# A change to a kernel

A Trainium2 kernel in Tile for eight cores. Each change is traced through the code before it is run; then its result is given, and at the end why.

## The inputs

From the reference program:

~~~python
D_MODEL = 1024
BATCH = 1
SEQ = 2048
DEPTH = 1
CHUNK = 64
Q_BLOCK = 128
EPS = 1e-6
MASK_VALUE = -1e30
MIN_FORGET = 1e-6
D_MIX = D_MODEL
S5_WIDTH = D_MIX // 4
DIFF_WIDTH = 3 * D_MIX // 8
HGRN_WIDTH = D_MIX - S5_WIDTH - DIFF_WIDTH
S5_GROUP = 16
S5_GROUPS = S5_WIDTH // S5_GROUP
S5_STATE = 64
S5_DT_MIN = 1e-3
S5_DT_MAX = 1e-1
DIFF_HEADS = 6
DIFF_VDIM = DIFF_WIDTH // DIFF_HEADS
DIFF_QKDIM = DIFF_VDIM // 2
HGRN_HEADS = 6
HGRN_DIM = HGRN_WIDTH // HGRN_HEADS
D_FF = 2816
CONV_WIDTH = 3
IN_SIZES = (S5_WIDTH,
            DIFF_WIDTH, DIFF_WIDTH, DIFF_WIDTH,
            HGRN_WIDTH, HGRN_WIDTH, HGRN_WIDTH, HGRN_WIDTH)
D_IN = sum(IN_SIZES)
kernel_name = "hybrid_s5_diffattn_hgrn2_convffn"
_first_inputs = setup_float32
_narrow_inputs = setup_float32
~~~

## The kernel

This version passes the check below. Parts that the changes do not touch are left out, as marked.

~~~python
import math
import ml_dtypes
import numpy as np
from concourse import mybir
import concourse.bass as bass
BF = mybir.dt.bfloat16
F32 = mybir.dt.float32
I32 = mybir.dt.int32
U16 = mybir.dt.uint16
ACT = mybir.ActivationFunctionType
ALU = mybir.AluOpType
AX = mybir.AxisListType
NC = 8
D = 1024
EPS = 1e-6
H = 6
C_U, C_Q, C_K, C_V = 0, 256, 640, 1024
C_HQ, C_HF, C_HI, C_HG = 1408, 1792, 2176, 2560
KW = H * 256
VW = H * 65
VX = 2 * VW + H
NT = 22
SLOPES = [2.0 ** (-8.0 * (i + 1) / H) for i in range(H)]
LEVELS = [64, 32, 16, 8]
def bf16(v):
    import struct
    u = struct.unpack("<I", struct.pack("<f", v))[0]
# ... lines 28 to 34 stand in the diff
    p = np.arange(128)
    rm = np.zeros((NC, 128, 512), np.float32)
    f32c = np.zeros((NC, 128, 16), np.float32)
    mk = np.zeros((NC, 128, H, 128), np.float32)
    qtab = np.zeros((NC, 1, KW), np.float32)
    for c in range(NC):
        q = p % 64
        i = 8 * q + c
        j = np.arange(512)
        R = np.maximum(j[None, :] - i[:, None], 0).astype(np.float64)
        R += np.where(j[None, :] >= 64 * (q[:, None] // 8) + 64, 1e30, 0.0)
        rm[c] = R
        iq = 8 * np.arange(16) + c
        dist = np.maximum(p[:, None] - iq[None, :], 0)
        vis = (p[:, None] < 64) | (np.arange(16)[None, :] >= 8)
# ... lines 50 to 55 stand in the diff
        f32c[c, :, 0:8] = (np.arange(8) < c)[None, :]
        f32c[c, :, 8:16] = 1.0 - f32c[c, :, 0:8]
    kaug = np.ones((6, NC, H, 256), np.float32)
    t = np.arange(256)
    for c in range(NC):
        jhi, jlo = 256 * c + 128 * (t // 128), t % 128
        for rr, v in enumerate((jhi, jlo, jhi, jlo)):
            kaug[rr, c] = v
    bfs = np.zeros((128, TBW + 768), np.float32)
    bfs[:, 0:128] = np.eye(128)
    t = np.arange(128)
    for li, hf in enumerate(LEVELS):
        m = (t[None, :] // hf == p[:, None] // hf + 1) & ((p[:, None] // hf) % 2 == 0)
        bfs[:, 128 + 128 * li:256 + 128 * li] = m
    bfs[:, 640:768] = M29 * ((t[None, :] // 8 == p[:, None] // 8) & (t[None, :] >= p[:, None]))
    z = np.zeros((H, 4, 32))
    for h in range(H):
# ... lines 73 to 76 left out
        for b in (32, 96):
            bfs[b:b + 2, 768 + h] = s1
            bfs[b + 2:b + 4, 768 + h] = s2
    bfs[:, ZO:ZO + 768] = z.reshape(1, -1)
    bfs[:, 1286:1292] = bfs[:, 768:774]
    bfs[[36, 100], 1286:1292] = 0.0
    for c in range(2):
        b = 64 * c
        bfs[b:b + 32, 774 + b:774 + b + 64] = 1.0
        bfs[b:b + 32, 902 + b + 36] = 1.0
# ... lines 87 to 92 stand in the diff
    ax = ("core_a", "core_b", "hbm")
    return {
        "s5_lambda_re": (None, ax, None),
        "s5_lambda_im": (None, ax, None),
        "s5_log_step": (None, ax),
        "s5_b_re": (None, ax, None, None),
        "s5_b_im": (None, ax, None, None),
        "s5_c_re": (None, ax, None, None),
        "s5_c_im": (None, ax, None, None),
    }
def kernel(tc, ins, outs):
    nc = tc.nc
    V, A, G, T, S = nc.vector, nc.scalar, nc.gpsimd, nc.tensor, nc.sync
    groups = [list(range(NC))]
# ... lines 107 to 112 left out
    with es:
        cst = es.enter_context(tc.sbuf_pool(name="cst", bufs=1))
        ps1 = es.enter_context(tc.psum_pool(name="ps1", bufs=2))
        ps2 = es.enter_context(tc.psum_pool(name="ps2", bufs=2))
        ps3 = es.enter_context(tc.psum_pool(name="ps3", bufs=2))
        mid = es.enter_context(tc.sbuf_pool(name="mid", bufs=1))
        sm = es.enter_context(tc.sbuf_pool(name="sm", bufs=2))
        def p1(name, shape, dt=F32):
            return ps1.tile(shape, dt, name=name, tag="p1")
        def p2(name, shape, dt=F32):
            return ps2.tile(shape, dt, name=name, tag="p2")
        def p3(name, shape, dt=F32):
            return ps3.tile(shape, dt, name=name, tag="p3")
# ... lines 126 to 142 left out
        atp = atx.enter_context(tc.sbuf_pool(name="atp", bufs=2, side="right"))
        pin = ExitStack()
        wip = pin.enter_context(tc.sbuf_pool(name="wip", bufs=1, side="right"))
        hgt = pin.enter_context(tc.sbuf_pool(name="hgt", bufs=1, side="right"))
        xs = wip.tile([128, 2, D], BF, name="xs", tag="xs")
        tbf = cst.tile([128, TBW], BF, name="tbf")
# ... lines 149 to 152 left out
        def wtile(src, pool=None, after=None):
            t = (pool or wst).tile([128, 8, 256], BF, name="w", tag="w")
            if after is not None:
                G.tensor_copy(t[:, 0, 0:2], after)
            S.dma_start(out=t[:], in_=src)
            return t
        wi = {}
        def load_wi(j):
            n = min(256, 2944 - 256 * j)
            t = wst.tile([128, 8, 256], BF, name="w", tag="w")
            S.dma_start(out=t[:, :, 0:n], in_=w_in[0, :, 256 * j:256 * j + n].rearrange("(k p) f -> p k f", p=128))
            wi[j] = t
        for g in range(2):
            (S if g == 0 else A).dma_start(out=xc[:, g], in_=x[0, bass.ds(pid * 256 + g * 128, 128), :])
        S.dma_start(out=tbf[:], in_=bfd[:, 0:TBW])
        A.dma_start(out=rows1[0:8, :], in_=ins["norm_mix_g"][0, :].rearrange("(a b) -> a b", b=128))
# ... lines 169 to 171 left out
        A.dma_start(out=xs[:], in_=xv[bass.ds(pid, 1), :, :].rearrange("o (g p) d -> p (o g) d", p=128))
        for j in (1, 7, 8, 6, 10, 11, 9, 0):
            load_wi(j)
        sK = wip.tile([128, KW], BF, name="sK")
        sV = wip.tile([128, VX], BF, name="sV")
# ... lines 177 to 180 left out
                (V if b == 32 else G).memset(kK[b:b + 32, r:r + 2].rearrange("p r f -> p (r f)").bitcast(F32), 0.0)
        for b in (32, 96):
            G.dma_start(out=kK[b:b + 6].rearrange("p r f -> p (r f)"), in_=kaugd[:, :])
        G.dma_start(out=tf32[:], in_=f32d[bass.ds(pid, 1), :, :].rearrange("o p f -> p (o f)"))
        ident = tbf[:, 0:128]
        hm = tbf[:, 128:768].rearrange("p (l t) -> p l t", t=128)
        E1 = tbf[:, 774:902]
        Eq = tbf[:, 902:1030]
# ... lines 189 to 194 stand in the diff
        mnot = tf32[:, 8:16]
        kvv = wip.tile([128, KN], F32, name="kvv")
        G.iota(kvv[:, 0:5], [[1, 5]], base=0, channel_multiplier=0, allow_small_or_imprecise_dtypes=True)
        G.iota(kvv[:, 5:69], [[4, 64]], base=4, channel_multiplier=0, allow_small_or_imprecise_dtypes=True)
        ABx = wip.tile([128, 2, 4, 32], BF, name="ABx")
        CAx = wip.tile([128, 2, 8, 32], BF, name="CAx")
        G.memset(ABx[:], 0.0)
        G.memset(CAx[:], 0.0)
        s5p = wip.tile([128, 3], BF, name="s5p")
# ... lines 204 to 207 left out
        braw = wip.tile([128, 2, 16], BF, name="braw")
        craw = wip.tile([32, 2, 64], BF, name="craw")
# ... lines 210 to 219 left out
        T.transpose(pt[:, 0:8], rows1[0:8, :], ident[0:8, 0:8])
# ... lines 221 to 225 left out
        def rms_scale(dst, ss, n, width):
            V.tensor_scalar(ss, ss, 1.0 / width, EPS, op0=ALU.mult, op1=ALU.add)
            G.tensor_tensor(dst, ss, mhalf[:, 0:n], op=ALU.pow)
        epsc = cst.tile([128, 1], F32, name="epsc")
        V.memset(epsc[:], EPS)
        def rms_act(dst, ss, width):
            A.activation(ss, ss, ACT.Ln, scale=1.0 / width, bias=epsc[:])
            A.activation(dst, ss, ACT.Exp, scale=-0.5)
        def norm_transpose(xt, gcol, dst, pool):
            ss = sm.tile([128, 2], F32, name="ss")
            rr = sm.tile([128, 2], F32, name="rr")
            for g in range(2):
                scr = p2("scr", [128, D])
                A.activation(scr[:], xt[:, g, :], ACT.Square, accum_out=ss[:, g:g + 1])
                rms_act(rr[:, g:g + 1], ss[:, g:g + 1], D)
            xnt = pool.tile([128, 2, D], BF, name="xnt", tag="xnt", bufs=1)
            for g in range(2):
                V.tensor_scalar(xnt[:, g, :], xt[:, g, :], rr[:, g:g + 1], None, op0=ALU.mult)
                tp = p1("tp", [128, 8, 128], BF)
                for k in range(8):
                    T.transpose(tp[:, k], xnt[:, g, k * 128:(k + 1) * 128], ident)
                V.tensor_tensor(dst(g), tp[:], gcol.unsqueeze(2).to_broadcast([128, 8, 128]), op=ALU.mult)
        hT = wip.tile([128, 8, 256], BF, name="hT")
        hsT = wip.tile([128, 8, 256], BF, name="hsT", tag="hsT")
        norm_transpose(xc, gmix, lambda g: hT[:, :, g * 128:(g + 1) * 128], wip)
        def proj_fm(col, src, n=256):
            j, o = col // 256, col % 256
            p = p1("pf", [128, 256])
            for k in range(8):
                T.matmul(p[:], lhsT=wi[j][:, k, o:o + 128], rhs=src[:, k, :], start=(k == 0), stop=(k == 7))
            return p
        def proj_tm(col, g, src, n=384):
            p = p1("ptm", [128, n])
            c0 = col
            while c0 < col + n:
                j, o = c0 // 256, c0 % 256
                m = min(256 - o, col + n - c0)
                for k in range(8):
                    T.matmul(p[:, c0 - col:c0 - col + m], lhsT=src[:, k, g * 128:(g + 1) * 128], rhs=wi[j][:, k, o:o + m],
# ... lines 265 to 267 left out
        for b in (32, 96):
            V.memset(sK[b:b + 32].bitcast(F32), 0.0)
        V.memset(sV[:, 0:2 * VW].rearrange("p (a e) -> p a e", e=65)[:, :, 64:65], 1.0)
        Qa = kvp.tile([128, H, 256], BF, name="Qa")
        for b in (32, 96):
            V.tensor_copy(Qa[b:b + 32], qs0[b:b + 32, :].unsqueeze(2).to_broadcast([32, H, 256]))
            A.dma_start(out=Qa[b + 5:b + 6].rearrange("p h t -> p (h t)"), in_=qtd[bass.ds(pid, 1), :, :].rearrange("o p f -> (o p) f"))
        for i in range(3):
            p = proj_fm(C_K + 128 * i, hT)
            for r in range(4):
                h, c = (4 * i + r) // 2, r % 2
                eng = V.tensor_copy if r < 2 else A.copy
                eng(sK[64 * c:64 * c + 32, h * 256:(h + 1) * 256], p[32 * r:32 * r + 32, :])
        for g in range(2):
            p = proj_tm(C_V, g, hT)
            V.tensor_copy(sV[:, g * VW:(g + 1) * VW].rearrange("p (h e) -> p h e", e=65)[:, :, 0:64],
                          p[:].rearrange("p (h e) -> p h e", e=64))
        sq = hgt.tile([128, KW], BF, name="sqk", tag="dl", bufs=2)
# ... lines 286 to 294 left out
        with tc.collective(replica_groups=groups, shared_outs=[kK[:], kV[:]], sems=1) as cc:
            (r_,) = cc.sems
            for c in range(2):
                cc.remote_dma_broadcast_einops(kK[64 * c:64 * c + 32], sK[64 * c:64 * c + 32], remote_sem=r_, repeat="R p f -> S p R f")
            cc.remote_dma_broadcast_einops(kV[:], sV[:], remote_sem=r_, repeat="R p f -> S p R f")
            cc.wait_inc(r_, 48, acquire=[kK[:], kV[:]])
        G.dma_start(out=rows1d[:], in_=ins["s5_d"][0, :].rearrange("(a b) -> a b", b=128))
        G.dma_start(out=rows2[0:8, :], in_=ins["norm_ffn_g"][0, :].rearrange("(a b) -> a b", b=128))
        G.dma_start(out=rows2[8:30, :], in_=ins["conv_b"][0, :].rearrange("(a b) -> a b", b=128))
        G.dma_start(out=rows2[30:96, :], in_=ins["conv_w"][0, :, :].rearrange("w (a b) -> (w a) b", b=128))
        for i, nm in enumerate(("diff_lambda_q1", "diff_lambda_k1", "diff_lambda_q2", "diff_lambda_k2")):
            G.dma_start(out=lamv[:, i], in_=ins[nm][0, :].partition_broadcast(128))
        G.dma_start(out=sublng[:], in_=ins["diff_subln_g"][0, :].partition_broadcast(128))
        G.dma_start(out=hnorm[:], in_=ins["hgrn_norm_g"][0, :].partition_broadcast(128))
# ... lines 309 to 326 left out
        def w1(name, shape, dt=F32):
            return wip.tile(shape, dt, name=name)
# ... lines 329 to 360 left out
        sq = hgt.tile([128, KW], BF, name="sqq", tag="dl", bufs=2)
        qn = wip.tile([128, KW], BF, name="qn", tag="xnt")
        A.activation(sq[:], Qa[:].rearrange("p h t -> p (h t)"), ACT.Square)
        tiny = cst.tile([128, 1], F32, name="tiny")
        V.memset(tiny[:], 1e-30)
        pk1 = p2("pk1", [128, 1024])
        pk2 = p2("pk2", [128, 512])
        for n in range(3):
            T.matmul(pk1[:, n * 512:(n + 1) * 512] if n < 2 else pk2[:], lhsT=Eq, rhs=sq[:, n * 512:(n + 1) * 512], start=True, stop=True)
        for n in range(3):
            qnf = hgt.tile([128, 512], F32, name="qnf", tag="dl", bufs=2)
            A.activation(qnf[:], pk1[:, n * 512:(n + 1) * 512] if n < 2 else pk2[:], ACT.Ln, bias=tiny[:])
            A.activation(qn[:, n * 512:(n + 1) * 512], qnf[:], ACT.Exp, scale=0.5)
        pw = w1("pw", [128, 2, 6])
        for a, b, o in ((0, 5, 0), (68, 69, 5)):
            tt(pw[:, :, o:o + b - a], ph[:, :, a:b], mg[:, a:b].unsqueeze(1).to_broadcast([128, 2, b - a]), ALU.mult)
# ... lines 377 to 382 left out
        tt(den, den, t1_, ALU.add)
        V.reciprocal(den, den)
        V.tensor_scalar(nre, pw[:, 0, 1:2], -1.0, None, op0=ALU.add)
        tt(cre, nre, lre, ALU.mult)
        tt(t1_, pw[:, 1, 1:2], lim, ALU.mult)
        tt(cre, cre, t1_, ALU.add)
# ... lines 389 to 391 left out
        tt(cim, cim, t1_, ALU.subtract)
        tt(cim, cim, den, ALU.mult)
        def cmul(ore, oim, are, aim, bre, bim, t):
            V.tensor_tensor(ore, are, bre, op=ALU.mult)
            V.tensor_tensor(t, aim, bim, op=ALU.mult)
            V.tensor_tensor(ore, ore, t, op=ALU.subtract)
            V.tensor_tensor(oim, are, bim, op=ALU.mult)
            V.tensor_tensor(t, aim, bre, op=ALU.mult)
            V.tensor_tensor(oim, oim, t, op=ALU.add)
        Bb = w1("Bb", [128, 2, 16])
        tb = w1("tb", [128, 16])
        cmul(Bb[:, 0], Bb[:, 1], cre.to_broadcast([128, 16]), cim.to_broadcast([128, 16]), braw[:, 0], braw[:, 1], tb[:])
        Cc = w1("Cc", [128, 2, 16])
        p = p2("ct", [64, 2, 32], BF)
        for i in range(2):
            T.transpose(p[:, i], craw[:, i], ident[0:32, 0:32])
# ... lines 408 to 412 left out
        for K_, O_, src_ in ((4, AB, Bb), (5, CA, Cc)):
            s4 = [128, K_, 16]
            cmul(O_[:, 0], O_[:, 1], pw[:, 0, 0:K_].unsqueeze(2).to_broadcast(s4), pw[:, 1, 0:K_].unsqueeze(2).to_broadcast(s4),
                 src_[:, 0].unsqueeze(1).to_broadcast(s4), src_[:, 1].unsqueeze(1).to_broadcast(s4), tc5[:, 0:K_])
        for e in range(2):
            pp = slice(64 * e, 64 * e + 64)
            cc_ = slice(16 * e, 16 * e + 16)
# ... lines 420 to 423 left out
        p = p2("wbt", [128, 2, 128], BF)
        for i in range(2):
            T.transpose(p[:, i], ABx[:, i].rearrange("p k c -> p (k c)"), ident)
        V.tensor_copy(s5s[:, 0:256], p[:].rearrange("p i n -> p (i n)"))
        p = p2("tpt", [128, 128])
# ... lines 429 to 433 left out
        with tc.collective(replica_groups=groups, shared_outs=[s5sa[:], s5ta[:]], sems=1) as cc:
            (r_,) = cc.sems
            cc.remote_dma_broadcast_einops(s5sa[:], s5s[:], remote_sem=r_, repeat="R p f -> S p R f")
            cc.remote_dma_broadcast_einops(s5ta[:], s5t[:], remote_sem=r_, repeat="R p f -> S p R f")
            cc.wait_inc(r_, 32, acquire=[s5sa[:], s5ta[:]])
        def maxpass(h, Rm, Qbd, Z):
            mx = sm.tile([128, 4], F32, name="mx")
            Cht = wip.tile([128, 1024], F32, name="Ch", tag="xs")
            Ch = Cht[:, 0:512]
            G.tensor_scalar(Ch, Rm[:, 0:512], -2.0 * SLOPES[h], None, op0=ALU.mult)
            mp = sm.tile([128, 4, 2], F32, name="mp")
            for u in (3, 2, 1, 0):
                for b0 in range(0, u + 1, 2):
                    nbk = min(2, u + 1 - b0)
# ... lines 448 to 454 stand in the diff
                        V.tensor_reduce(mp[:, u, 0:1] if b0 == 0 else mp[:, u, 1:2], p[:, 0:512 * npl], axis=AX.X, op=ALU.max)
                    if u == 3 and b0 == 2:
                        V.tensor_tensor(mp[:, u, 0:1], mp[:, u, 0:1], mp[:, u, 1:2], op=ALU.max)
                    if npl < nbk:
                        V.tensor_tensor_reduce(p[:, 512 * npl:512 * nbk], p[:, 512 * npl:512 * nbk], Ch, 1.0,
                                               -3e38 if u == 0 else mp[:, u, 0:1], op0=ALU.add, op1=ALU.max,
                                               accum_out=mx[:, u:u + 1])
            V.tensor_scalar(mx[:], mx[:], -1.0, None, op0=ALU.mult)
            V.tensor_copy(Z[:, h, :, 4], mx[:])
            V.tensor_tensor(Z[:, h, :, 5], mx[:], Z[:, h, :, 4], op=ALU.subtract)
            p = p2("ra", [128, 2, 512])
            for c in range(2):
                for u in range(4):
                    T.matmul(p[64 * c + 32:64 * c + 64, c, u * 64:(u + 1) * 64], lhsT=Z[64 * c:64 * c + 64, h, u],
                             rhs=ident[64 * c:64 * c + 64, 64 * c:64 * c + 64], start=True, stop=True)
            for c in range(2):
                b = 64 * c + 32
                V.tensor_copy(Qa[b:b + 32, h, :], p[b:b + 32, c, 0:256])
        kmx = sm.tile([128, H], F32, name="kmx")
        V.tensor_reduce(kmx[:], kV[:, :, KMC:KMC + H].rearrange("p r h -> p h r"), axis=AX.X, op=ALU.max)
        V.tensor_scalar(kmx[:], kmx[:], 0.25, None, op0=ALU.mult)
        half = cst.tile([128, H], F32, name="half")
        V.memset(half[:], 0.5)
        G.tensor_tensor(kmx[:], kmx[:], half[:], op=ALU.pow)
        pk = wip.tile([128, H, 256], BF, name="pk", tag="hsT")
        for r in range(NC):
            V.tensor_tensor(pk[:, :, 32 * r:32 * r + 32], Qa[:, :, 32 * r:32 * r + 32],
                            kK[:, r].rearrange("p (h a s) -> p h a s", h=H, s=8)[:, :, :, bass.ds(pid, 1)].rearrange("p h a o -> p h (a o)"), op=ALU.mult)
        uq = wip.tile([128, H, 256], BF, name="uq", tag="xs")
        V.tensor_tensor(uq[:], qn[:].rearrange("p (h t) -> p h t", h=H), kmx[:].unsqueeze(2).to_broadcast([128, H, 256]), op=ALU.mult)
        pkf = pk[:].rearrange("p h t -> p (h t)")
        uqf = uq[:].rearrange("p h t -> p (h t)")
        Qaf = Qa[:].rearrange("p h t -> p (h t)")
        pk1 = p2("pk1", [128, 1024])
        pk2 = p2("pk2", [128, 512])
        gp = sm.tile([128, 4], F32, name="gp")
# ... lines 491 to 494 left out
        for o_, a, b in ((pk1[:], 0, 1024), (pk2[:], 1024, 1536)):
            for c in range(2):
                q32 = slice(64 * c + 32, 64 * c + 64)
                V.scalar_tensor_tensor(Qaf[q32, a:b], uqf[q32, a:b], -1.0, o_[q32, :], op0=ALU.mult, op1=ALU.add)
            V.tensor_tensor_reduce(o_, uqf[:, a:b], o_, 1.0, 0.0, op0=ALU.add, op1=ALU.max,
                                   accum_out=gp[:, a // 1024:a // 1024 + 1])
        V.tensor_tensor(gp[:, 2:3], gp[:, 0:1], gp[:, 1:2], op=ALU.max)
        fl = sm.tile([128, 1], BF, name="fl")
        V.tensor_scalar(fl[:], gp[:, 2:3], 66.0, None, op0=ALU.is_gt)
        onec = cst.tile([128, 1], BF, name="onec")
        V.memset(onec[:], 1.0)
        pfl = p2("pfl", [1, 1])
        T.matmul(pfl[:], lhsT=fl[:], rhs=onec[:], start=True, stop=True)
        fli = sm.tile([1, 1], I32, name="fli")
        V.tensor_copy(fli[:], pfl[:])
        def kblk(c, h, j):
            return kK[64 * c:64 * c + 64, j // 2, h * 256 + (j % 2) * 128:h * 256 + (j % 2) * 128 + 128]
# ... lines 512 to 540 stand in the diff
            p = proj_fm(C_HF + 128 * i, hT)
            V.tensor_scalar(ff[:, i], p[:], -40.0, None, op0=ALU.max)
        A.activation(ff[:], ff[:], ACT.Exp, scale=-1.0)
        V.tensor_scalar(ff[:], ff[:], 999999.0, None, op0=ALU.min)
        lf = hgt.tile([128, 3, 256], F32, name="lf", tag="dl", bufs=2)
        A.activation(lf[:], ff[:], ACT.Ln, bias=1.0)
        fo = hgt.tile([128, 768], BF, name="fo", tag="el", bufs=2)
        A.activation(fo[:], lf[:].rearrange("p i t -> p (i t)"), ACT.Exp, scale=-1.0)
        G.tensor_tensor(kk[:].rearrange("p i t -> p (i t)"), ff[:].rearrange("p i t -> p (i t)"), fo[:], op=ALU.mult)
        bb = hgt.tile([128, 3, 256], F32, name="bb")
        ones = cst.tile([128, 1], F32, name="ones")
        V.memset(ones[:], 1.0)
        for i in range(3):
            V.tensor_tensor_scan(bb[:, i], ones[:].to_broadcast([128, 256]), lf[:, i], 0.0, op0=ALU.mult, op1=ALU.subtract)
        for i in range(3):
            p = proj_fm(C_HQ + 128 * i, hT)
            V.tensor_scalar(qq[:, i], p[:], -40.0, None, op0=ALU.max)
# ... lines 558 to 560 left out
        for src in (qq, sg):
            sf_ = src[:].rearrange("p a b -> p (a b)")
            e1 = hgt.tile([128, 768], BF, name="e1", tag="el", bufs=2)
            e2 = hgt.tile([128, 768], F32, name="e2", tag="dl", bufs=2)
            e3 = hgt.tile([128, 768], BF, name="e3", tag="el", bufs=2)
            A.activation(e1[:], sf_, ACT.Exp, scale=-1.0)
            A.activation(e2[:], e1[:], ACT.Ln, bias=1.0)
            A.activation(e3[:], e2[:], ACT.Exp, scale=-1.0)
            V.tensor_tensor(sf_, sf_, e3[:], op=ALU.mult)
        G.tensor_tensor(sg[:].rearrange("p g (h e) -> p (g h) e", e=64), sg[:].rearrange("p g (h e) -> p (g h) e", e=64),
                        hnorm[:].unsqueeze(1).to_broadcast([128, 12, 64]), op=ALU.mult)
# ... lines 572 to 578 left out
        STW = 3 * 64 + 3 + 16
        st = hgp.tile([128, STW], F32, name="st")
        sta = hgp.tile([128, NC, STW], F32, name="sta")
        A.activation(st[:, 192:195], bb[:, :, 255], ACT.Exp)
        bbf = bb[:].rearrange("p i t -> p (i t)")
        kkf = kk[:].rearrange("p i t -> p (i t)")
        qqf = qq[:].rearrange("p i t -> p (i t)")
# ... lines 586 to 589 left out
        def scores(lh, rh, li):
            for e in range(2):
                hp = slice(64 * e, 64 * e + 64)
                for i0, ni in ((0, 2), (2, 1)):
                    p = p1("hs", [128, 4, 128])
                    for i in range(i0, i0 + ni):
                        for g in range(2):
                            ts_ = slice(g * 128, (g + 1) * 128)
                            T.matmul(p[:, (i - i0) * 2 + g], lhsT=lh[hp, i, ts_], rhs=rh[hp, i, ts_], start=True, stop=True)
                    o_ = SM[:, e, i0:i0 + ni].rearrange("p i g t -> p (i g) t")
                    m_ = hm[:, li].unsqueeze(1).to_broadcast([128, 2 * ni, 128])
# ... lines 601 to 604 left out
        dl = hgt.tile([128, 768], F32, name="dl", tag="dl", bufs=2)
        bv = bbf.rearrange("p (n b) -> p n b", b=8)
        G.tensor_tensor(dl[:].rearrange("p (n b) -> p n b", b=8), bv, bv[:, :, 3:4].to_broadcast([128, 96, 8]), op=ALU.subtract)
        XD = hgt.tile([128, 3, 256], BF, name="XD", tag="X", bufs=2)
        XQ = hgt.tile([128, 3, 256], BF, name="XQ", tag="X", bufs=2)
        el = hgt.tile([128, 768], BF, name="el", tag="el", bufs=2)
        A.activation(el[:], dl[:], ACT.Exp, bias=m20[:])
        V.tensor_tensor(XQ[:].rearrange("p i t -> p (i t)"), el[:], qqf, op=ALU.mult)
        el = hgt.tile([128, 768], BF, name="el", tag="el", bufs=2)
        A.activation(el[:], dl[:], ACT.Exp, scale=-1.0)
# ... lines 615 to 617 left out
        el = hgt.tile([128, 768], BF, name="el", tag="el", bufs=2)
        A.activation(el[:], bbf, ACT.Exp)
        V.tensor_tensor(qe[:].rearrange("p i t -> p (i t)"), el[:], qqf, op=ALU.mult)
        ke = hgt.tile([128, 3, 256], BF, name="ke", tag="X", bufs=2)
        el = hgt.tile([128, 768], BF, name="el", tag="el", bufs=2)
        for i in range(3):
            A.activation(el[:, i * 256:(i + 1) * 256], bb[:, i], ACT.Exp, scale=-1.0, bias=bb[:, i, 255:256])
        V.tensor_tensor(ke[:].rearrange("p i t -> p (i t)"), el[:], kkf, op=ALU.mult)
        keT = hgt.tile([128, 2, 384], BF, name="keT", tag="el", bufs=2)
        for g in range(2):
            p = p1("ket", [128, 384], BF)
            for i in range(3):
                T.transpose(p[:, i * 128:(i + 1) * 128], ke[:, i, g * 128:(g + 1) * 128], ident)
# ... lines 631 to 666 left out
        with tc.collective(replica_groups=groups, shared_outs=[sta[:]], sems=1) as cc:
            (r_,) = cc.sems
            cc.remote_dma_broadcast_einops(sta[:], st[:], remote_sem=r_, repeat="R p f -> S p R f")
            cc.wait_inc(r_, 16, acquire=[sta[:]])
        for li, hf in enumerate([128] + LEVELS):
# ... lines 672 to 675 left out
            X = hgt.tile([128, 3, 256], BF, name="X", tag="X", bufs=2)
# ... lines 677 to 707 left out
        S.dma_start(out=wglu[:], in_=ins["s5_w_glu"][0].rearrange("(k p) f -> p k f", p=128))
        def wff_src(i):
            nm = ("w_up", "w_gate")[i % 2]
            return ins[nm][0, :, (i // 2) * 256:(i // 2 + 1) * 256].rearrange("(k p) f -> p k f", p=128)
        wfs = [wtile(wff_src(i)) for i in range(5)]
        post = hgs.enter_context(tc.sbuf_pool(name="hgo", bufs=1))
        sub8 = cst.tile([128, 64], F32, name="sub8")
        V.tensor_scalar(sub8[:], sublng[:], 0.8, None, op0=ALU.mult)
        mixT = atp.tile([128, 8, 256], BF, name="mixT", bufs=1)
        lam = cst.tile([128, 8], F32, name="lam")
# ... lines 718 to 743 left out
        def hgrn_out(sbd):
            Yc = post.tile([128, 2, 384], F32, name="Yc", tag="D")
            for i in range(3):
                for g in range(2):
                    p = pa("ho", [128, 128])
                    T.matmul(p[:], lhsT=qe[:, i, g * 128:(g + 1) * 128], rhs=sbd[:, i], start=True, stop=False)
                    for e in range(2):
                        vs = slice(i * 128 + e * 64, i * 128 + e * 64 + 64)
# ... lines 752 to 754 left out
                    A.copy(Yc[:, g, i * 128:(i + 1) * 128], p[:])
            sqc = post.tile([128, 2, 384], F32, name="sqc", tag="B")
            ssx = post.tile([128, 12], F32, name="ssx")
            rrx = post.tile([128, 12], F32, name="rrx")
            V.tensor_tensor(sqc[:], Yc[:], Yc[:], op=ALU.mult)
            V.tensor_reduce(ssx[:], sqc[:].rearrange("p g (h e) -> p (g h) e", e=64), axis=AX.X, op=ALU.add)
            rms_act(rrx[:], ssx[:], 64)
            V.tensor_tensor(Yc[:].rearrange("p g (h e) -> p (g h) e", e=64), Yc[:].rearrange("p g (h e) -> p (g h) e", e=64),
                            rrx[:].unsqueeze(2).to_broadcast([128, 12, 64]), op=ALU.mult)
# ... lines 764 to 766 left out
        def hgrn_fin(ycb):
            for g in range(2):
                p = p1("yct", [128, 3, 128], BF)
                for i in range(3):
                    T.transpose(p[:, i], ycb[:, g, i * 128:(i + 1) * 128], ident)
                A.copy(mixT[:, 5:8, g * 128:(g + 1) * 128], p[:])
        def s5_carry(stm):
# ... lines 774 to 777 left out
            mlr = mless.unsqueeze(2).to_broadcast([128, 8, 8])
            are, aim = (s5ta[:, :, 129 + i].unsqueeze(1).to_broadcast([128, 8, 8]) for i in range(2))
            G.tensor_tensor(M[:, :, 0, 0], are, mlr, op=ALU.mult)
            G.tensor_tensor(M[:, :, 0, 0], M[:, :, 0, 0], mnot.unsqueeze(2).to_broadcast([128, 8, 8]), op=ALU.add)
# ... lines 782 to 785 left out
            for r in range(1, NC - 1):
                V.tensor_tensor(xn2[:], M[:, r], xin[:].unsqueeze(2).to_broadcast([128, 2, 2, 8]), op=ALU.mult)
                V.tensor_tensor(xin[:], xn2[:, 0], xn2[:, 1], op=ALU.add)
                V.tensor_tensor(xin[:], xin[:], stm[:, r].rearrange("p (i q) -> p i q", i=2), op=ALU.add)
# ... lines 790 to 792 left out
            for i in range(2):
                V.tensor_tensor(xt8[:], s5ta[:, :, 128], xin[:, i], op=ALU.mult)
                V.tensor_tensor(zin[:, i, :, 0], zin[:, i, :, 0], xt8[:], op=ALU.add)
                V.tensor_tensor_scan(zz[:, i].rearrange("p q j -> p (q j)"), r4[:].rearrange("p q j -> p (q j)"),
                                     zin[:, i].rearrange("p q j -> p (q j)"), 0.0, op0=ALU.mult, op1=ALU.add)
# ... lines 798 to 802 left out
            V.tensor_tensor(XP[:, 0, :, 1:64], zin[:, 0, :, 0:63], zt[:, 0, :, 0:63], op=ALU.subtract)
            V.tensor_tensor(XP[:, 1, :, 1:64], zin[:, 1, :, 0:63], zt[:, 1, :, 0:63], op=ALU.add)
            return XP, zt
        def sigm(o, a):
            A.activation(o, a, ACT.Exp, scale=-1.0)
            A.activation(o, o, ACT.Ln, bias=1.0)
            A.activation(o, o, ACT.Exp, scale=-1.0)
        def s5_out(XP, zt):
# ... lines 811 to 822 left out
            for f in range(2):
                V.scalar_tensor_tensor(ysf[:, f], uT[:, f], pc1[:, 8 + f:9 + f], py[:, f], op0=ALU.mult, op1=ALU.add)
            y2 = post.tile([128, 2, 256], F32, name="y2")
            A.activation(y2[:], ysf, ACT.Square)
            V.tensor_scalar(y2[:], y2[:], 0.0713548162726, 1.59576912161, op0=ALU.mult, op1=ALU.add)
# ... lines 828 to 830 left out
            V.tensor_tensor(zg[:], y2[:], ysf, op=ALU.mult)
            return zg
        def s5_fin(zg):
            for m in range(2):
                p = p1("glu", [128, 256])
                for k in range(2):
                    T.matmul(p[:], lhsT=wglu[:, k, m * 128:(m + 1) * 128], rhs=zg[:, k], start=(k == 0), stop=(k == 1))
                t = sm.tile([128, 256], F32, name="tg")
# ... lines 839 to 849 stand in the diff
            if h == 2:
                ycb_ = hgrn_out(sbd_)
            if h == 3:
                hgrn_fin(ycb_)
                zg_ = s5_out(*xp_)
            if h == 4:
                s5_fin(zg_)
                hgs.close()
                xmp = es.enter_context(tc.sbuf_pool(name="xmp", bufs=1))
                gfin = xmp.tile([128, D], BF, name="gfin")
# ... lines 860 to 938 stand in the diff
            for n in range(2):
                for k in (0, 1, 5, 6, 7, 2, 3, 4):
                    T.matmul(p[:, n * 512:(n + 1) * 512], lhsT=mixT[:, k, g * 128:(g + 1) * 128],
                             rhs=wof[k // 2][:, k % 2, n * 512:(n + 1) * 512], start=(k == 0), stop=(k == 4))
            V.tensor_tensor(xm[:, g], p[:], xc[:, g], op=ALU.add)
        atx.close()
        ph1.close()
# ... lines 946 to 952 left out
        with tc.collective(replica_groups=groups, shared_outs=[halo[:, 1:9, :]], sems=1) as cc:
            (r_,) = cc.sems
            cc.remote_dma_broadcast_einops(halo[:, 1:9, :], hs_[:], remote_sem=r_, repeat="R p f -> S p R f")
            cc.wait_inc(r_, 16, acquire=[halo[:, 1:9, :]])
        V.tensor_copy(h2[:, :, 0:2], halo[:, bass.ds(pid, 1), :].rearrange("p o (k t) -> p (o k) t", t=2))
        act = fin.tile([128, NT, 256], BF, name="act")
        wfs += [wtile(wff_src(i), wsb, after=halo[:, 1, 0:2]) for i in range(9, 17)]
        wfs += [wtile(wff_src(i), after=halo[:, 1, 0:2]) for i in range(17, 22)]
        wds = []
        for q in range(11):
            t = fin.tile([128, 2, D], BF, name="wd", tag="wd", bufs=11)
            G.tensor_copy(t[:, 0, 0:2], halo[:, 1, 0:2])
            S.dma_start(out=t[:], in_=ins["w_down"][0, q * 256:(q + 1) * 256, :].rearrange("(k p) f -> p k f", p=128))
            wds.append(t)
        cb = pc2[:, 8:30]
        cw = [pc2[:, 30 + 22 * w:52 + 22 * w] for w in range(3)]
        for t in range(NT):
            wup, wgt = wfs[2 * (t // 2)], wfs[2 * (t // 2) + 1]
            cs = slice((t % 2) * 128, (t % 2) * 128 + 128)
            if t % 2 == 0:
                pug = p2("pug", [128, 2, 512])
                pu = pug[:, 0, 0:258]
                pg = pug[:, 1, 0:256]
            else:
                pu = p1("pu", [128, 258])[:]
                pg = p3("pg", [128, 256])[:]
# ... lines 979 to 984 left out
            V.scalar_tensor_tensor(u2[:], pu[:, 1:257], cw[1][:, t:t + 1], u2[:], op0=ALU.mult, op1=ALU.add)
            V.scalar_tensor_tensor(u2[:], pu[:, 0:256], cw[0][:, t:t + 1], u2[:], op0=ALU.mult, op1=ALU.add)
# ... lines 987 to 992 left out
        for g in range(2):
            p = p2("dn", [128, D])
# ... lines 995 to 998 left out
            V.tensor_tensor(xm[:, g], p[:], xm[:, g], op=ALU.add)
            ss = sm.tile([128, 1], F32, name="ssf")
            rr = sm.tile([128, 1], F32, name="rrf")
            scr = p2("scr", [128, D])
            A.activation(scr[:], xm[:, g], ACT.Square, accum_out=ss[:])
            rms_scale(rr[:], ss[:], 1, D)
            of = fin.tile([128, D], BF, name="of", bufs=2)
            V.scalar_tensor_tensor(of[:], xm[:, g], rr[:], gfin[:], op0=ALU.mult, op1=ALU.mult)
            with tc.collective(replica_groups=groups, shared_outs=[oall[:, g]], sems=1) as cc:
                (r_,) = cc.sems
                cc.remote_dma_broadcast_einops(oall[:, g], of[:], remote_sem=r_, repeat="R p f -> S p R f")
                cc.wait_inc(r_, 16, acquire=[oall[:, g]])
            S.dma_start(out=out[0, :, :].rearrange("(r g p) f -> g p r f", g=2, p=128)[g], in_=oall[:, g])
~~~

## The check

Each version is built for the chip and then run in the instruction-level simulator with its race detector on. The run must end, and the outputs must be finite and agree with the reference within bounds. A version can fail by a data race, a semaphore race, a deadlock, NaN or inf, wrong values, a read of memory that it has not written, or a refusal by the build. The simulator fills memory that was never written with NaN and refuses most reads of bytes that still belong to an earlier tile. Tile gives a tile its slot at its first write; tiles of one tag take their slots in the order in which the code first writes them, while other ready work may be reordered; a deadlock over slots is found when the kernel is built.

## Change 1, to the kernel above

~~~diff
--- before.py
+++ after.py
@@ -28,7 +28,7 @@
     u = (u + 0x7FFF + ((u >> 16) & 1)) & 0xFFFF0000
     return struct.unpack("<f", struct.pack("<I", u))[0]
 M29 = 2.0 ** 29
-TBW = 2060 - 768
+TBW = 2060 - 768 + 64
 ZO = TBW
 KMC = 2 * VW
 def core_tables():
@@ -50,6 +50,7 @@
         for h in range(H):
             m = -2.0 * SLOPES[h] * dist + np.where(vis, 0.0, -1e30)
             mk[c, 0:16, h] = mk[c, 64:80, h] = m.T
+            mk[c, 16, h] = mk[c, 80, h] = -1e30
         il = 8 * np.arange(256) + c
         for h in range(H):
             qtab[c, 0, h * 256:(h + 1) * 256] = [bf16(-SLOPES[h] * v) for v in il]
@@ -87,6 +88,10 @@
         bfs[b:b + 32, 1030 + b + 36] = -0.5
         for rr in range(32, 38):
             bfs[b + rr, 1158 + b + rr] = 1.0
+    for b in (0, 64):
+        bfs[b:b + 16, 1292:1308] = np.eye(16)
+        bfs[b + 16, 1324:1340] = 1.0
+        bfs[b:b + 16, 1340:1356] = np.eye(16)
     bt = ml_dtypes.bfloat16
     return rm, f32c, kaug.astype(bt).reshape(6, NC * H * 256), bfs.astype(bt), qtab.astype(bt), mk.astype(bt)
 def input_shard_spec():
@@ -189,6 +194,7 @@
         Es = tbf[:, 1030:1158]
         Ia = tbf[:, 1158:1286]
         qs0 = tbf[:, 1286:1292]
+        pat = tbf[:, 1292:1356].rearrange("p (a q) -> p a q", a=2)
         Mk = cst.tile([128, H, 128], BF, name="Mk")
         G.dma_start(out=Mk[:], in_=mkd[bass.ds(pid, 1), :, :, :].rearrange("o p h f -> p (o h) f"))
         mless = tf32[:, 0:8]
@@ -448,7 +454,7 @@
                     p = p2("sm", [128, 1024])
                     for bi in range(nbk):
                         r = b0 + bi
-                        T.matmul(p[:, bi * 512:(bi + 1) * 512].rearrange("p (r t) -> p r t", r=2), lhsT=Qbd[:, h, u],
+                        T.matmul(p[:, bi * 512:(bi + 1) * 512].rearrange("p (r t) -> p r t", r=2), lhsT=Qbd[:, h % 3, u],
                                  rhs=kK[:, 2 * r:2 * r + 2, h * 256:(h + 1) * 256], start=True, stop=True)
                     npl = nbk - 1 if b0 + nbk == u + 1 else nbk
                     if npl > 0:
@@ -512,29 +518,32 @@
         def vblk(h, j):
             o = (j % 2) * VW + h * 65
             return kV[:, j // 2, o:o + 65]
+        PDs = [atp.tile([128, 2, 2, 8, 128], BF, name="PD%d" % i, bufs=1) for i in range(2)]
+        for t in PDs:
+            for c in range(2):
+                G.memset(t[:, c].rearrange("p d j q -> p (d j q)").bitcast(F32), 0.0)
         unsafe = nc.values_load(fli[0:1, 0:1], min_val=0, max_val=128)
         with tc.If(unsafe > 0):
             if True:
                 Rm = wip.tile([128, 1024], F32, name="Rm", tag="hsT")
                 S.dma_start(out=Rm[:, 0:512], in_=rmd[bass.ds(pid, 1), :, :].rearrange("o p f -> p (o f)"))
-                PT0 = atp.tile([128, 2, 9, 256], BF, name="PT")
-                PT1 = atp.tile([128, 2, 9, 256], BF, name="PT")
-                Zt = PT0[:].rearrange("p c r l -> p (c r l)")[:, 0:768]
+                Zt = atp.tile([128, 2, 8, 128], BF, name="PF")[:].rearrange("p c j q -> p (c j q)")[:, 0:768]
                 S.dma_start(out=Zt, in_=bfd[:, ZO:ZO + 768])
                 Z = Zt.rearrange("p (h u m) -> p h u m", h=H, u=4)
-                Qbd = PT1[:].rearrange("p c r l -> p (c r l)")[:, 0:H * 512].rearrange("p (h u m) -> p h u m", h=H, u=4)
-                G.memset(Qbd, 0.0)
-                for c in range(2):
-                    V.tensor_copy(Qbd[64 * c:64 * c + 64, :, :, 64 * c:64 * c + 64],
-                                  Qa[64 * c:64 * c + 64].rearrange("p h (u q) -> p h u q", u=4))
-                    b = 64 * c + 32
-                    V.tensor_copy(Qbd[b:b + 32, :, :, 64 * c:64 * c + 64],
-                                  qs0[b:b + 32, :].unsqueeze(2).unsqueeze(3).to_broadcast([32, H, 4, 64]))
+                Qb = [wip.tile([128, 3, 4, 128], BF, name="Qb%d" % i, tag=("xs", "xnt")[i]) for i in range(2)]
+                for i in range(2):
+                    G.memset(Qb[i][:], 0.0)
+                    for c in range(2):
+                        V.tensor_copy(Qb[i][64 * c:64 * c + 64, :, :, 64 * c:64 * c + 64],
+                                      Qa[64 * c:64 * c + 64, 3 * i:3 * i + 3].rearrange("p h (u q) -> p h u q", u=4))
+                        b = 64 * c + 32
+                        V.tensor_copy(Qb[i][b:b + 32, :, :, 64 * c:64 * c + 64],
+                                      qs0[b:b + 32, 3 * i:3 * i + 3].unsqueeze(2).unsqueeze(3).to_broadcast([32, 3, 4, 64]))
                 for h in range(H):
-                    maxpass(h, Rm, Qbd, Z)
+                    maxpass(h, Rm, Qb[h // 3], Z)
         ff = hgt.tile([128, 3, 256], F32, name="ff", tag="dl", bufs=2)
-        kk = hgt.tile([128, 3, 256], BF, name="kk")
-        qq = hgt.tile([128, 3, 256], BF, name="qq")
+        kk = wip.tile([128, 3, 256], BF, name="kk", tag="sV")
+        qq = wip.tile([128, 3, 256], BF, name="qq", tag="sK")
         vv = hgp.tile([128, 2, 384], BF, name="vv")
         sg = hgp.tile([128, 2, 384], BF, name="sg")
         for i in range(3):
@@ -839,11 +848,74 @@
                 V.tensor_scalar(t[:], p[:], -40.0, None, op0=ALU.max)
                 sigm(t[:], t[:])
                 V.tensor_tensor(mixT[:, m], t[:], zg[:, m], op=ALU.mult)
-        idd = [ident[64 * c:64 * c + 64, 64 * c:64 * c + 16].unsqueeze(1) for c in range(2)]
-        for h in range(H):
+        pend = []
+        def pop():
+            if pend:
+                pend.pop(0)()
+        Yats = {}
+        def pv(h, PF, PD, po, c):
+            for g in range(2):
+                for j in range(8 * g + 8):
+                    if j < 8 * g:
+                        w = PF[:, c, j]
+                    else:
+                        w = PD[:, c, g, j - 8 * g]
+                    T.matmul(po[:, g * 2 + c, 0:65], lhsT=w, rhs=vblk(h, j),
+                             start=(c == 0 and g == 0 and j == 0), stop=(c == 1 and g == 1 and j == 15))
+        def head_out(h, po):
             e_ = h % 2
             if e_ == 0:
-                Yat = atp.tile([128, 2, 128], F32, name="Yat")
+                Yats[h // 2] = atp.tile([128, 2, 128], F32, name="Yat")
+            Yat = Yats[h // 2]
+            rs = sm.tile([128, 4], F32, name="rs")
+            t1 = sm.tile([128, 2, 64], F32, name="t1")
+            pov = po[:].rearrange("p (g c) e -> p g c e", c=2)
+            V.reciprocal(rs[:], po[:, :, 64])
+            V.tensor_scalar(rs[:, 1:4:2], rs[:, 1:4:2], lam[:, 4:5], None, op0=ALU.mult)
+            ya = Yat[:, :, e_ * 64:(e_ + 1) * 64]
+            V.tensor_tensor(ya, pov[:, :, 0, 0:64], rs[:, 0:3:2].unsqueeze(2).to_broadcast([128, 2, 64]), op=ALU.mult)
+            V.tensor_tensor(t1[:], pov[:, :, 1, 0:64], rs[:, 1:4:2].unsqueeze(2).to_broadcast([128, 2, 64]), op=ALU.mult)
+            V.tensor_tensor(ya, ya, t1[:], op=ALU.subtract)
+            if e_ == 1:
+                kt = h // 2
+                sq = atp.tile([128, 2, 128], F32, name="sqa", bufs=1)
+                ssx = sm.tile([128, 4], F32, name="ssa")
+                rrx = sm.tile([128, 4], F32, name="rra")
+                V.tensor_tensor(sq[:], Yat[:], Yat[:], op=ALU.mult)
+                V.tensor_reduce(ssx[:], sq[:].rearrange("p g (h e) -> p (g h) e", e=64), axis=AX.X, op=ALU.add)
+                rms_act(rrx[:], ssx[:], 64)
+                yb = atp.tile([128, 2, 128], BF, name="yb")
+                for g in range(2):
+                    for e in range(2):
+                        V.scalar_tensor_tensor(yb[:, g, e * 64:e * 64 + 64], Yat[:, g, e * 64:e * 64 + 64],
+                                               rrx[:, 2 * g + e:2 * g + e + 1], sub8[:], op0=ALU.mult, op1=ALU.mult)
+                return yb
+        yRs = {}
+        def pair_send(kt, yb):
+            p = p3("ybt", [128, 2, 128], BF)
+            for g in range(2):
+                T.transpose(p[:, g], yb[:, g], ident)
+            yS = atp.tile([128, 8, 32], BF, name="yS")
+            yR = atp.tile([128, 8, 32], BF, name="yR")
+            V.tensor_copy(yS[:].rearrange("p s a -> p (s a)"), p[:].rearrange("p g t -> p (g t)"))
+            with tc.collective(replica_groups=groups, shared_outs=[yR[:]], sems=1) as cc:
+                (r_,) = cc.sems
+                cc.remote_dma_broadcast_einops(yR[:], yS[:], remote_sem=r_, rearrange="R P S F -> S P R F")
+                cc.wait_inc(r_, 16, acquire=[yR[:]])
+            yRs[kt] = yR
+        def pair_recv(kt):
+            V.tensor_copy(mixT[:, 2 + kt].rearrange("p (a r) -> p r a", r=8), yRs[kt][:])
+        def finish_head(h, po):
+            yb = head_out(h, po)
+            if yb is not None and h < H - 1:
+                pend.append(lambda: None)
+                pend.append(lambda: pair_send(h // 2, yb))
+                pend.extend([lambda: None] * 3)
+                pend.append(lambda: pair_recv(h // 2))
+            elif yb is not None:
+                pair_send(h // 2, yb)
+                pair_recv(h // 2)
+        for h in range(H):
             if h == 1:
                 sbd_, stm_ = hgrn_carry()
                 xp_ = s5_carry(stm_)
@@ -860,79 +932,54 @@
                 G.dma_start(out=gfin[:], in_=ins["final_norm_g"][:].partition_broadcast(128))
                 wsx = ExitStack()
                 wsb = wsx.enter_context(tc.sbuf_pool(name="wsb", bufs=12, reuse_waits="tile"))
-            PT = atp.tile([128, 2, 9, 256], BF, name="PT")
-            for r0 in (0, 4):
-                pc_ = [p2("st", [128, 1024]) for c in range(2)]
+            PF = atp.tile([128, 2, 8, 128], BF, name="PF")
+            PD = PDs[h % 2]
+            def tri(dst, c, a, first=True, last=True):
+                cp = slice(64 * c, 64 * c + 64)
+                w = 128 - 32 * a
+                for d in range(2):
+                    for u in range(2):
+                        T.matmul(dst[:, 2 * d + u], lhsT=kblk(c, h, 8 * d + 2 * a + u),
+                                 rhs=Qa[cp, h, 128 * d + 32 * a:128 * d + 128],
+                                 start=(first and d == 0 and u == 0), stop=False)
+                for d in range(2):
+                    T.matmul(dst[:, 2 * d:2 * d + 2, 0:32], lhsT=Mk[cp, h], rhs=pat[cp], start=False, stop=(last and d == 1))
+            for c in range(2):
+                cp = slice(64 * c, 64 * c + 64)
+                p = p2("st", [128, 8, 128])
+                for j in range(8):
+                    T.matmul(p[:, j], lhsT=kblk(c, h, j), rhs=Qa[cp, h, 128:256], start=(j % 4 == 0), stop=(j % 4 == 3))
+                A.activation(PF[:, c], p[:], ACT.Exp)
+                if c == 1:
+                    pop()
+            p = p2("st", [128, 2, 4, 128])
+            for c in range(2):
+                tri(p[:, c], c, 0)
+            A.activation(PD[:, :, :, 0:2].rearrange("p c d j q -> p (c d) (j q)"),
+                         p[:].rearrange("p c (d u) q -> p (c d) (u q)", u=2), ACT.Exp)
+            pop()
+            p = p2("st", [128, 2, 512])
+            for c in range(2):
+                tri(p[:, c, 0:384].rearrange("p (b q) -> p b q", q=96), c, 1)
+            for c in range(2):
+                A.activation(PD[:, c, :, 2:4, 32:128], p[:, c, 0:384].rearrange("p (d u q) -> p d u q", d=2, u=2), ACT.Exp)
+            pop()
+            p = p2("st", [128, 1024])
+            for a_, w, o in ((2, 64, 0), (3, 32, 512)):
+                pz = p[:, o:o + 8 * w].rearrange("p (c b q) -> p c b q", c=2, b=4)
                 for c in range(2):
-                    cp = slice(64 * c, 64 * c + 64)
-                    for rb in (r0, r0 + 2):
-                        for r in (rb, rb + 1):
-                            o = (r - r0) * 256
-                            T.matmul(pc_[c][:, o + 16 * r:o + 256], lhsT=kblk(c, h, r), rhs=Qa[cp, h, 16 * r:256], start=(r == rb), stop=False)
-                            if r > 0:
-                                T.matmul(pc_[c][:, o:o + 16 * r], lhsT=kblk(c, h, 16 - r), rhs=Qa[cp, h, 256 - 16 * r:256],
-                                         start=False, stop=False)
-                        o = (rb - r0) * 256
-                        dB = pc_[c][:, o:o + 512].rearrange("p (r l) -> p r l", l=256)[:, (1 if rb == 0 else 0):2, 0:16]
-                        T.matmul(dB, lhsT=Mk[cp, h], rhs=idd[c].to_broadcast([64, 1 if rb == 0 else 2, 16]), start=False, stop=False)
-                        dA = pc_[c][:, o + 16 * rb:o + 16 * rb + 32].rearrange("p (r e) -> p r e", e=16)
-                        dA = bass.AP(dA.tensor, dA.offset, [list(dA.ap[0]), [272, 2], [1, 16]])
-                        T.matmul(dA, lhsT=Mk[cp, h], rhs=idd[c].to_broadcast([64, 2, 16]), start=False, stop=True)
+                    tri(pz[:, c], c, a_, first=(c == 0), last=(c == 1))
                 for c in range(2):
-                    A.activation(PT[:, c, r0:r0 + 4, :].rearrange("p r l -> p (r l)"), pc_[c][:], ACT.Exp)
-            pl = p2("sl", [128, 2, 512])
-            for c in range(2):
-                T.matmul(pl[:, c, 0:128], lhsT=kblk(c, h, 8), rhs=Qa[64 * c:64 * c + 64, h, 128:256], start=True, stop=False)
-                T.matmul(pl[:, c, 0:16], lhsT=Mk[64 * c:64 * c + 64, h], rhs=ident[64 * c:64 * c + 64, 64 * c:64 * c + 16], start=False, stop=True)
-            A.activation(PT[:, :, 8, 128:256], pl[:, :, 0:128], ACT.Exp)
-            po = p3("po", [65, 2, 256])
-            for c in range(2):
-                for j in range(16):
-                    if j <= 8:
-                        src = PT[:, c, j, 16 * j:256]
-                    else:
-                        src = PT[:, c, 16 - j, 0:256 - 16 * j]
-                    T.matmul(po[:, c, 16 * j:256], lhsT=vblk(h, j), rhs=src, start=(j == 0), stop=(j == 15))
-            oT = atp.tile([65, 2, 256], BF, name="oT")
-            A.copy(oT[:], po[:])
-            pt_ = p3("otp", [128, 4, 66], BF)
-            for g in range(2):
-                for c in range(2):
-                    T.transpose(pt_[:, g * 2 + c, 0:65], oT[:, c, g * 128:(g + 1) * 128], ident[0:65, 0:65])
-            rs = sm.tile([128, 4], F32, name="rs")
-            V.reciprocal(rs[:], pt_[:, :, 64])
-            for g in range(2):
-                V.tensor_scalar(rs[:, 2 * g + 1:2 * g + 2], rs[:, 2 * g + 1:2 * g + 2], lam[:, 4:5], None, op0=ALU.mult)
-                t1 = sm.tile([128, 64], F32, name="t1")
-                V.tensor_scalar(t1[:], pt_[:, 2 * g + 1, 0:64], rs[:, 2 * g + 1:2 * g + 2], None, op0=ALU.mult)
-                V.scalar_tensor_tensor(Yat[:, g, e_ * 64:(e_ + 1) * 64], pt_[:, 2 * g, 0:64], rs[:, 2 * g:2 * g + 1], t1[:],
-                                       op0=ALU.mult, op1=ALU.subtract)
-            if e_ == 1:
-                kt = h // 2
-                sq = atp.tile([128, 2, 128], F32, name="sqa", bufs=1)
-                ssx = sm.tile([128, 4], F32, name="ssa")
-                rrx = sm.tile([128, 4], F32, name="rra")
-                V.tensor_tensor(sq[:], Yat[:], Yat[:], op=ALU.mult)
-                V.tensor_reduce(ssx[:], sq[:].rearrange("p g (h e) -> p (g h) e", e=64), axis=AX.X, op=ALU.add)
-                rms_act(rrx[:], ssx[:], 64)
-                yb = atp.tile([128, 2, 128], BF, name="yb")
-                for g in range(2):
-                    for e in range(2):
-                        V.scalar_tensor_tensor(yb[:, g, e * 64:e * 64 + 64], Yat[:, g, e * 64:e * 64 + 64],
-                                               rrx[:, 2 * g + e:2 * g + e + 1], sub8[:], op0=ALU.mult, op1=ALU.mult)
-                p = p3("ybt", [128, 2, 128], BF)
-                for g in range(2):
-                    T.transpose(p[:, g], yb[:, g], ident)
-                yS = atp.tile([128, 8, 32], BF, name="yS")
-                yR = atp.tile([128, 8, 32], BF, name="yR")
-                V.tensor_copy(yS[:].rearrange("p s a -> p (s a)"), p[:].rearrange("p g t -> p (g t)"))
-                with tc.collective(replica_groups=groups, shared_outs=[yR[:]], sems=1) as cc:
-                    (r_,) = cc.sems
-                    cc.remote_dma_broadcast_einops(yR[:], yS[:], remote_sem=r_, rearrange="R P S F -> S P R F")
-                    cc.wait_inc(r_, 16, acquire=[yR[:]])
-                V.tensor_copy(mixT[:, 2 + kt].rearrange("p (a r) -> p r a", r=8), yR[:])
-                if kt == 2:
-                    wfs += [wtile(wff_src(i), wsb, after=yR[:, 0, 0:2]) for i in range(5, 9)]
+                    A.activation(PD[:, c, :, 2 * a_:2 * a_ + 2, 32 * a_:128],
+                                 pz[:, c].rearrange("p (d u) q -> p d u q", d=2), ACT.Exp)
+            pop()
+            po = p3("po", [128, 4, 66])
+            pend.insert(0, lambda h=h, PF=PF, PD=PD, po=po: pv(h, PF, PD, po, 0))
+            pend.insert(1, lambda h=h, PF=PF, PD=PD, po=po: (pv(h, PF, PD, po, 1), finish_head(h, po)))
+            if h == H - 1:
+                while pend:
+                    pop()
+        wfs += [wtile(wff_src(i), wsb, after=yRs[2][:, 0, 0:2]) for i in range(5, 9)]
         xm = xmp.tile([128, 2, D], F32, name="xm")
         for g in range(2):
             p = p2("op", [128, D])
~~~

### Trace

1. Hunks in order.
 - `TBW` grows by 64 columns to 1356. `bfs` and `tbf` widen with it, and `ZO` follows.
 - `mk` gets rows 16 and 80 set to -1e30.
 - `bfs` columns 1292 to 1355 get two eyes and a row of ones; `pat` views them in `tbf`.
 - `maxpass` takes its stationary operand from `Qbd[:, h % 3, u]`.
 - `PDs`, two 8 KiB tiles in `atp`, are zeroed before the `If`.
 - Inside the `If`, `PT0`/`PT1` go. `Zt` moves to tag "PF", and `Qb[0]`, `Qb[1]` take `wip` tags "xs" and "xnt".
 - `kk` and `qq` move from `hgt` to `wip` tags "sV" and "sK".
 - The head loop is rewritten with `PF`, `PD`, `tri`, `pv`, the `pend` list, and the split into `pair_send` and `pair_recv`. The `wfs` extension moves behind the loop.

2. Tables. `bfs` has 1356 + 768 = 2124 columns and z fills 1356 to 2123. The older writes end at column 1291 (`1286:1292`), so columns 1292 to 1355 belong to the new entries alone. `bfd[:, 0:TBW]` loads 1356 columns into the 1356-column `tbf`, so `pat` is written by that DMA. As `(a q)` with a=2, a=0 is 1292–1323 (eye, then 16 zero columns) and a=1 is 1324–1355 (row 16 ones, then eye). How `bfd` is declared is left out.

3. Does the mask matmul give the right thing? Key block 8d+2a+u holds tokens 128·(8d+2a+u) onward, and its diagonal queries start at local index 16·(8d+2a+u), which is 128d+32a+16u. `tri` streams queries from 128d+32a.
 - For u=0 the diagonal is columns 0 to 15, and pat's a=0 eye hits them.
 - For u=1 columns 0 to 15 precede the block and get -1e30 from row 16; columns 16 to 31 get the eye.
 Rows 17 to 63 of `Mk` and of `pat` are zero. Shapes are [64,128] by [64,2,32] into [128,2,32]. The mask is right.

4. `maxpass` and its buffers. The printed lines that touch tag "xs" of `wip` (declared `bufs=1`):
 - `xs = wip.tile([128, 2, D], ..., tag="xs")`
 - `uq = wip.tile(..., tag="xs")`
 - new: `Qb = [wip.tile([128, 3, 4, 128], BF, ..., tag=("xs", "xnt")[i]) ...]`
 - unchanged, inside `maxpass`: `Cht = wip.tile([128, 1024], F32, name="Ch", tag="xs")`

 None of them gives its own `bufs`, so tag "xs" has one slot. Suspicion: does `Cht` need the slot while `Qb[0]` is still wanted?

5. Running the `If` body by hand. `G.memset(Qb[0][:], 0.0)` is the first write of `Qb[0]`, after `uq` is released (its last printed reads come before the `If`). `Qb[0]` takes the slot. `Qb[1]` takes "xnt" once `qn` is released. Its fill reads `Qa` and `qs0` only, so this part proceeds.
 Then `maxpass(0, Rm, Qb[0], Z)`. Its first instruction, `G.tensor_scalar(Ch, Rm[:, 0:512], ...)`, is the first write of `Cht`, on the slot `Qb[0]` occupies. It must wait for the release of `Qb[0]`, which depends on every accessor of that tile, among them the matmuls with `lhsT=Qbd[:, h % 3, u]` for h = 0, 1 and 2.

6. Can those matmuls finish without `Ch`? Tag "p2" has two slots (`ps2`, `bufs=2`). For h=0:
 - u=3, b0=0: nbk=2, npl=2; only `tensor_reduce`; the tile is released.
 - u=3, b0=2: nbk=2, b0+nbk=4=u+1, so npl=1; `tensor_tensor_reduce(..., Ch, ...)` must run before the release. One slot is held.
 - u=2, b0=0: npl=2; released through the second slot.
 - u=2, b0=2: nbk=1, npl=0; needs `Ch`. The second slot is held.
 - u=1, b0=0: nbk=2, npl=1; its "sm" tile needs a third p2 slot, and both wait on `Ch`.

 So the matmuls for u=1 and u=0 of head 0, and all of heads 1 and 2, cannot issue. `Qb[0]` is never released, `Cht` is never written, and `Ch` never exists. The cycle is: `Cht` slot, then `Qb[0]` release, then later matmuls, then p2 slot, then `tensor_tensor_reduce`, then `Ch`.

7. Could reordering escape? Tiles of one tag are first written in code order, so `Cht` cannot precede `Qb[0]`. Its slot is the only one of that tag. Before the change `Qbd` lived in `PT1` of `atp` and "xs" held only `Cht` inside the `If`, so no such cycle stood there. That `unsafe > 0` is decided at run time does not matter: the body is scheduled when the kernel is built, and the slot cycle is found there.

8. Remaining places.
 - `Zt` in "PF" is [128,2,8,128], or 2048 elements, of which 768 are used. It is used only inside the `If`, and the head loop's `PF` tiles come later.
 - `kk` needs 1536 bytes and `sV` is 1572 bytes (VX = 786); `qq` needs 1536 and `sK` holds 3072. The readers of `sK` and `sV` that are printed are the broadcasts before.
 - Is space at risk? `PT` (2×9216) and `oT` (2×1024) go; `PF` (2×4096) and `PDs` (16384) come, and `hgt` loses 3072. `tbf` adds 128 and `t1` 512. Net growth is about 4 KiB in `atp` against 3 KiB freed, and the total cannot be formed from the printed lines.

9. `PD` coverage. For pair a, columns below 32a stay at the memset zero, since every later write is `32*a:128`. The a=0 merge is legal: c and d steps are 2048 and 1024, and two rows of j by 128 are contiguous. Banks: a=0 uses 512 columns per c; a=1 uses 384 in each bank; a=2 uses 8·64 = 512 in bank 0; a=3 uses 256 in bank 1. `start` is set once per bank, and later outputs find cleared bits, as the PSUM page of the Trainium skill describes.

10. `pv`: `po` is 4·66·4 = 1056 bytes, one bank, with a single start on the first matmul; the other three column groups overwrite where their bits are clear. Each head pops four times. Head h+1 pops pv0(h), pv1(h) with `finish_head`, and then two further entries, so after an odd head the next head pops a filler and `pair_send`. The remaining fillers and `pair_recv` follow the next head's two inserted entries. `PF` has two slots and `PDs` alternate, read one head later. The last head drains `pend`, so `yRs[2]` exists before the `wfs` line.

11. Weighing. The head loop, masks and PSUM groups hold on the printed lines. The one fault is certain on every schedule: `Qb[0]` and `Cht` share the one "xs" slot while each needs the other to make progress. The forecast is a slot deadlock reported while building. A refusal for space is a lesser possibility, because the pool totals are not visible.

Verdict before the run: it deadlocks (chance of passing: 5 in 100).

### Result

The version deadlocked.

~~~text
concourse.bass_interp.DeadlockException: Deadlock detected!
Tile Ch_653 (needed by I-654, InstTensorScalarPtr from kernel.py::449) is waiting for a slot of tag 'xs' of pool 'wip' (bufs=1); all of that tag's slots are held by Qb0_640.
Tile sm_673 (needed by I-674, InstMatmult from kernel.py::457) is waiting for a slot of tag 'p2' of pool 'ps2' (bufs=2); all of that tag's slots are held by sm_660, sm_670.
If the tiles on a line above must be live at the same time, raise bufs= for their tag or give some of them another tag.
Core 0, ins I-665, InstCustomDveAnt from kernel.py::465 deadlocked waiting for instruction I-654, InstTensorScalarPtr from kernel.py::449 to complete in instruction I-665
Core 0, ins I-672, InstCustomDveAnt from kernel.py::465 deadlocked waiting for instruction I-654, InstTensorScalarPtr from kernel.py::449 to complete in instruction I-672
Core 0, ins I-675, InstMatmult from kernel.py::457 deadlocked waiting for instruction I-674, InstMatmult from kernel.py::457 to start in instruction I-675
Core 0, ins I-676, InstTensorReduce from kernel.py::461 deadlocked waiting for instruction I-674, InstMatmult from kernel.py::457 to complete in instruction I-676
Core 0, ins I-676, InstTensorReduce from kernel.py::461 deadlocked waiting for instruction I-675, InstMatmult from kernel.py::457 to complete in instruction I-676
Core 0, ins I-677, InstCustomDveAnt from kernel.py::465 deadlocked waiting for instruction I-674, InstMatmult from kernel.py::457 to complete in instruction I-677
Core 0, ins I-677, InstCustomDveAnt from kernel.py::465 deadlocked waiting for instruction I-675, InstMatmult from kernel.py::457 to complete in instruction I-677
Core 0, ins I-677, InstCustomDveAnt from kernel.py::465 deadlocked waiting for instruction I-676, InstTensorReduce from kernel.py::461 to complete in instruction I-677
Core 0, ins I-679, InstMatmult from kernel.py::457 deadlocked 
~~~

## Trying a fix

Steps 4 to 6 found this: Ch_653, needed by I-654, waits for the one "xs" slot held by Qb0_640; sm_673, needed by I-674, waits for "p2" slots held by sm_660 and sm_670. `Ch` needs storage outside `Qb[0]`'s slot; the unused half of `Rm` supplies it.

~~~diff
--- before.py
+++ after.py
@@ -445,6 +445,5 @@
         def maxpass(h, Rm, Qbd, Z):
             mx = sm.tile([128, 4], F32, name="mx")
-            Cht = wip.tile([128, 1024], F32, name="Ch", tag="xs")
-            Ch = Cht[:, 0:512]
+            Ch = Rm[:, 512:1024]
             G.tensor_scalar(Ch, Rm[:, 0:512], -2.0 * SLOPES[h], None, op0=ALU.mult)
             mp = sm.tile([128, 4, 2], F32, name="mp")
~~~

`Rm` is 1024 columns wide and only its first 512 are loaded or read, so `Ch` fits in the rest and takes no slot. Each head's rewrite waits only for earlier reductions, which closes the cycle at no cost in space. The rewritten head loop was never reached by a run to the end; a second fault there, or one of values, is the remaining risk, and a pass is more likely than not. Chance of passing: 77 in 100.

The patched version failed with a data race.

~~~text
concourse.bass_interp.WorkerRaceCondition: Worker process crashed during simulation: 1 (exit code 1), 2 (exit code 1), 3 (exit code 1), 4 (exit code 1), 5 (exit code 1), 6 (exit code 1), 7 (exit code 1), 8 (exit code 1)
Worker 1 raised bass_rust.PsumBankConflict: PSUM bank conflict (core 0): PE WRITE(st_1443) and the earlier PE WRITE(st_1443) both use PSUM bank 4, partitions 0-31, and nothing orders them: the earlier instruction is PE instruction #660 and engine PE is only synchronized with PE instructions through #634. PSUM collision: two Tensor Engine matmuls from different row tiles (stationary operands at SBUF partitions 0 and 64, tiling mode 64x128) write the same PSUM bank quadrant (partitions 0-127 and 0-127) without ordering. The PE array runs different row tiles of one tiling mode concurrently; on tr [cut]
[cut]
~~~

### A second try, on top of the first

The slot deadlock is gone; the run now shows a fault that it hid and that step 9 passed over by counting columns only. Two PE writes of st_1443 meet in PSUM bank 4, the earlier being #660 with PE ordered only through #634; their stationary operands start at SBUF partitions 0 and 64. The rest is cut. In `pz` both values of `c` share a bank: pair 2 puts 2·4·64 = 512 columns in the first, pair 3 puts 2·4·32 = 256 in the second. `tri` takes `kblk`, `Qa` and `Mk` at `64 * c`, so these are two row tiles, which run concurrently and which Tile leaves to queue order. Each `c` needs its own bank, which holds 256 + 128 = 384 columns of the 512. "PF", pair 0 and pair 1 already separate `c`, and `pv` contracts over all 128 partitions.

~~~diff
--- before.py
+++ after.py
@@ -964,12 +964,12 @@
                 A.activation(PD[:, c, :, 2:4, 32:128], p[:, c, 0:384].rearrange("p (d u q) -> p d u q", d=2, u=2), ACT.Exp)
             pop()
-            p = p2("st", [128, 1024])
-            for a_, w, o in ((2, 64, 0), (3, 32, 512)):
-                pz = p[:, o:o + 8 * w].rearrange("p (c b q) -> p c b q", c=2, b=4)
+            p = p2("st", [128, 2, 512])
+            for a_, w, o in ((2, 64, 0), (3, 32, 256)):
                 for c in range(2):
-                    tri(pz[:, c], c, a_, first=(c == 0), last=(c == 1))
+                    tri(p[:, c, o:o + 4 * w].rearrange("p (b q) -> p b q", q=w), c, a_, first=(a_ == 2), last=(a_ == 3))
+            for a_, w, o in ((2, 64, 0), (3, 32, 256)):
                 for c in range(2):
                     A.activation(PD[:, c, :, 2 * a_:2 * a_ + 2, 32 * a_:128],
-                                 pz[:, c].rearrange("p (d u) q -> p d u q", d=2), ACT.Exp)
+                                 p[:, c, o:o + 4 * w].rearrange("p (d u q) -> p d u q", d=2, u=2), ACT.Exp)
             pop()
             po = p3("po", [128, 4, 66])
~~~

Each bank of the tile now takes writes from one row tile only. One `start` per bank falls on pair 2, and pair 3 writes disjoint columns whose bits that start cleared; the one `stop` ends pair 3. The exponentials read after both pairs, so no group is read half done. The tile keeps its 4096 bytes. Values in the rewritten loop have not yet been compared, and the left-out lines could hold another fault, but the printed layout is consistent. Chance of passing: 82 in 100.

The patched version passed the check.

The run confirms that both patches together pass: the build finds no slot cycle, and the race is gone. They cure both faults and keep the change. `Ch` takes an unused half of `Rm`, which breaks the slot cycle; the exponentials of pair 2 now follow pair 3's matmuls. The result does not show whether the run entered the `If` body, and the patched version was not run on a chip.

## Why change 1 failed

The first rule is Tile's: tiles of one tag share its `bufs` slots, a slot is freed only after every accessor, and first writes keep code order. Before the change `Qbd` lay in `PT1` of `atp`, and inside the `If` the tag "xs" held `Cht` alone.

The second rule is in the PSUM page of the Trainium skill: two TensorE writes from different row tiles of one tiling mode into one bank and quadrant collide when they run at the same time, disjoint columns or not, and software has to order them or keep them apart, for example in separate banks. Between two such writes within one tile, as here, Tile adds nothing beyond queue order. Before the change each `c` had its own `pc_` tile, and its own 512 columns of `pl`. The change's last "st" tile broke that by splitting the banks by pair instead of by `c`.

On a chip. The build stops while the instructions are being ordered, so no program exists and nothing reaches a chip.

The trace in hindsight. Steps 4 to 6 decided the first result: the shared single slot, then the p2 count by hand. Steps 9 and 11 missed the second fault. The column counts and `start` flags of step 9 are right, but it did not ask which row tile writes each bank, so step 11 is wrong that the head loop and PSUM groups hold and that there is one fault.

Step 10 counts the four `pop()` calls rightly, but "after an odd head the next head pops a filler and `pair_send`" holds only after head 1. After head 3 a filler and `pair_recv(0)` stand ahead, so head 4 pops those and `pair_send(1)` waits until head 5. The conclusion that `yRs[2]` exists before the `wfs` line stands. Step 8's doubt about space is closed by the pass of the patched version, whose patches add no storage and leave the `kk`, `qq`, `pat` and `pend` lines alone.

To carry over. When a tile moves to another tag, count that tag's slots and list every tile of it, including those made in helpers called while the moved tile is live. Check that no tile which must wait for the moved tile's slot is needed, directly or through the slots of another tag, by the moved tile's remaining uses. When matmuls are repacked into PSUM banks, list for each bank the start partitions of the stationary operands as well as the columns.
